# A change to a kernel

A Trainium2 kernel in raw Bass. Each change is traced through the code before it is run; then its result is given, and at the end why.

## The inputs

From the reference program:

~~~python
D_MODEL = 1024
BATCH = 1
SEQ = 128
DEPTH = 2
DEC_BATCH = 1
DEC_SEQ = 512
PAST_LEN = 128
GRID_W = 64
HEAD_DIM = 64
MLA_HEADS = 6
MLA_Q_LORA = 256
MLA_KV_LORA = 128
MLA_NOPE = 64
MLA_ROPE = 32
MLA_V = 64
NA_HEADS = 4
NA_WIN_ROWS = 8
NA_WIN_COLS = 16
GQA_HEADS = 6
GQA_KV_HEADS = 2
MIX_W = MLA_HEADS * MLA_V + NA_HEADS * HEAD_DIM + GQA_HEADS * HEAD_DIM
D_FF = -(-8 * D_MODEL // (3 * 256)) * 256
ROPE_THETA = 10000.0
Q_BLOCK = 128
EPS = 1e-6
NEG_INF = -1e30
OFF_CKV = MLA_Q_LORA
OFF_KROPE = OFF_CKV + MLA_KV_LORA
OFF_NA = OFF_KROPE + MLA_ROPE
OFF_GQA = OFF_NA + 3 * NA_HEADS * HEAD_DIM
OFF_GK = OFF_GQA + GQA_HEADS * HEAD_DIM
OFF_GV = OFF_GK + GQA_KV_HEADS * HEAD_DIM
IN_COLS = OFF_GV + GQA_KV_HEADS * HEAD_DIM
kernel_name = 'hybrid_mla_natten_gqa_diffusion_step'
~~~

The reference program's inputs, by name, type and shape:

~~~text
x_prompt: float32 [1, 128, 1024]
x_sample: float32 [1, 512, 1024]
cache_mla_ckv: float32 [1, 2, 128, 128]
cache_mla_krope: float32 [1, 2, 128, 32]
cache_na_k: float32 [1, 2, 128, 4, 64]
cache_na_v: float32 [1, 2, 128, 4, 64]
cache_gqa_k: float32 [1, 2, 128, 2, 64]
cache_gqa_v: float32 [1, 2, 128, 2, 64]
c: float32 [1, 1024]
c_ctx: float32 [1024]
w_ada: float32 [2, 1024, 6144]
b_ada: float32 [2, 6144]
norm_mix_g: float32 [2, 1024]
norm_ffn_g: float32 [2, 1024]
w_in: float32 [2, 1024, 1824]
mla_q_norm_g: float32 [2, 256]
mla_kv_norm_g: float32 [2, 128]
w_q_up: float32 [2, 256, 576]
w_kv_up: float32 [2, 128, 768]
na_rpb: float32 [2, 4, 15, 31]
gqa_q_norm_g: float32 [2, 64]
gqa_k_norm_g: float32 [2, 64]
w_out: float32 [2, 1024, 1024]
w_gate: float32 [2, 1024, 2816]
w_up: float32 [2, 1024, 2816]
w_down: float32 [2, 2816, 1024]
final_norm_g: float32 [1024]
~~~

## The kernel

This version passes the check below. Parts that the changes do not touch are left out, as marked.

~~~python
from contextlib import ExitStack
import concourse.bass as bass
from concourse import mybir
F32 = mybir.dt.float32
F32R = mybir.dt.float32r
ALU = mybir.AluOpType
ACT = mybir.ActivationFunctionType
AX = mybir.AxisListType
P = 128
DM = 1024
KD = DM // P
LAT, CTX, T = 512, 128, 640
HALF = T // 2
NT = T // P
DEPTH = 2
EPS = 1e-6
GRID_W, ROWS = 64, 8
OFF_CKV, OFF_KR, OFF_G = 256, 384, 416
G_K = OFF_G + 384
G_V = OFF_G + 512
OFF_NA = G_V + 128
NA_Q, NA_K, NA_V = OFF_NA, OFF_NA + 256, OFF_NA + 512
IN_COLS = OFF_NA + 768
G_CHUNKS = 4
IC = 6
ICW = IN_COLS // IC
QW = 576
FB = 2816 // 256
NADA = 48
ADA1 = 16
RING1, RING2, RING3 = 8, 3, 7
BY_PE = 4
FIRST = list(range(BY_PE, ADA1))
GATE = list(range(40, NADA))
GATE_AT = [0, 0, 0, 0, 1, 2, 3, 4, 4]
GATE_LATE = GATE[GATE_AT[-1]:]
REST = list(range(ADA1, GATE[0]))
REST_AT = [0, 0, 5, 10, 15, 20, 24]
AHEAD = [list(range(NADA * b // (FB - 1), NADA * (b + 1) // (FB - 1))) for b in range(FB - 1)] + [[]]
HF_DVE = (0, 4, 7)
NORM_BANK = [5, 3, 1, 3, 1]
POOLED = 5
KEYS = 768
WIN = 713
MLA_SCALE = 96.0 ** -0.5
HD_SCALE = 0.125
HEADS = [("na", h) for h in range(4)] + [("mla", h) for h in range(6)] + [("gqa", h) for h in range(6)]
PAIR_TILE = [3, 4, 0, 1, 2, 5, 6, 7]
NH = len(HEADS)
NP = NH // 2
UNITS = 5 * NH
TS = 5 * NH + NP
NA_M = [(0, 1), (0, 2), (1, 3), (2, 3)]
NA_OFF = [0, 256, 640, 1024]
NA_COLS = 1280
def na_range(m):
    if m == 4:
        return 0, 3
    ns = [n for n in range(4) if NA_M[n][0] <= m <= NA_M[n][1]]
    return ns[0], ns[-1]
def key_slot(g):
    kind, h = HEADS[g]
    return (h // 3, h % 3 == 0) if kind == "gqa" else (g % 2, True)
def prep_steps(g):
    kind, h = HEADS[g]
    if kind == "mla":
        s = [("Qa", g), ("Ka", g), ("QKb", g)]
        if h < 2:
            s.append(("Kpe", g))
        return s
    return [("Ka", g), ("Qa", g), ("Qb", g)] if key_slot(g)[1] else [("Qa", g), ("Qb", g)]
def schedule():
    def before_bank7(g):
        steps = [("BM", g)] if HEADS[g][0] == "na" else []
        return steps + [("C", g)]
    slots = 5 * NH + 7
    extra = [[] for _ in range(2 * slots)]
    def spread(steps, first, count):
        for n, st in enumerate(steps):
            extra[2 * first + n * 2 * count // len(steps)].append(st)
# ... lines 81 to 125 left out
SCHED = schedule()
HEAD0 = [("M",) + s for s in prep_steps(0)]
MISC = [s[1:] for s in HEAD0 + SCHED if s[0] == "M"]
MISC_AT = {s: n for n, s in enumerate(MISC)}
NM = len(MISC)
T_AT = {s: n for n, s in enumerate([s for s in SCHED if s[0] in ("T", "TP")])}
S_AT = {s: n for n, s in enumerate([s for s in SCHED if s[0] == "S"])}
NV = 5
LATE_G = 3
def misc_bank(what, g):
    return {"Qa": 4, "Qb": 5}.get(what, 7) if g == 0 else 7
def latent_bank(e):
    return {0: 1, 1: 3, 2: 6, 3: 1}[e]
def query_bank(n):
    return 1 + 2 * (n % 2)
def kind_of_pair(pair):
    return HEADS[2 * pair][0]
def v_at(pair):
    return pair if pair < 2 else pair - 3
def last_t_of(g):
    return T_AT[("T", g, 4)]
def build(nc, a, out):
    ctx = ExitStack()
    with ctx:
        def sem(name):
            return ctx.enter_context(nc.semaphore(name))
        def sb(name, shape, dt=F32, scope=ctx):
            return scope.enter_context(nc.sbuf_tensor(name, shape, dt))
# ... lines 154 to 156 left out
        still = sb("still", [P, 512], F32R, s0)
        s0.close()
        ada_w = sb("ada_w", [P, 2, DM])
        mod = sb("mod", [P, DEPTH, NADA, 2])
        coef = sb("coef", [P, 2, KD, 2])
        rstd = sb("rstd", [P, T])
# ... lines 163 to 165 left out
        warm = sb("warm", [P, 1])
        b_ada = sb("b_ada", [P, DEPTH, NADA])
        norm_g = sb("norm_g", [P, DEPTH, 2, KD])
        fin_g = sb("fin_g", [P, KD])
# ... lines 170 to 240 left out
        K = sb("K", [P, 2, 2, KEYS], F32R)
        Q = sb("Q", [P, 2, 2, T], F32R)
# ... lines 243 to 245 left out
        V = sb("V", [P, 2, 2, 6, 192], F32R)
        ztmp = sb("ztmp", [P, 512])
        wkv_raw = sb("wkv_raw", [P, KEYS])
        ps = ctx.enter_context(nc.psum_tensor("ps", [P, 8, 512], F32))
# ... lines 250 to 341 left out
        dve_own = sem("dve_own")
        dots = sem("dots")
        pool_own = sem("pool_own")
        act_own = sem("act_own")
# ... lines 346 to 350 left out
        XD = KD + FB * KD
        def settled(eng, passed):
            eng.sem_inc(passed, 1)
        block = ctx.enter_context(nc.Block())
        def v_slots(pair, q, t0, n):
            v = V[:, pair % 2, q, t0:t0 + n, :]
            return bass.AP(tensor=v.tensor, offset=v.offset, ap=[list(v.ap[0]), [192, n], [128, 2], [1, 64]])
        def v_sources(g, q):
            kind, h = HEADS[g]
            pair = g // 2
            res = []
            for slot in range(2):
                c0 = NA_V + 64 * (h + slot) if kind == "na" else G_V + 64 * ((h + slot) // 3)
                cc = 64 * (h + slot) if kind == "na" else 64 * ((h + slot) // 3)
                cache = vc_na if kind == "na" else vc_g
                d0 = 128 * slot
                res.append((V[:, pair % 2, q, 0:NT, d0:d0 + 64], z[:, 0:NT, c0:c0 + 64], V[:, pair % 2, 0, 0:NT, d0:d0 + 64]))
                res.append((V[:, pair % 2, q, 5, d0:d0 + 64], cache[:, cc:cc + 64], V[:, pair % 2, 0, 5, d0:d0 + 64]))
            return res
        def ring_of(l, t):
            if l:
                return RING3, t
            if t >= GATE[0]:
                return 2, t - GATE[0]
            return (RING1, t - BY_PE) if t < ADA1 else (RING2, t - ADA1)
        def ada_slot(l, t):
            ring, n = ring_of(l, t)
            slot = n % ring
            if slot < 2:
                where = ada_w[:, slot]
            elif l:
                where = ada_wf[:, slot - 2]
            elif slot < RING2:
                where = ada_wq[:, slot - 2]
            else:
                where = ada_w1[:, slot - RING2]
            return where, ada_in[slot], 16 * (len(slot_users(l, t)) + 1), dot_at(l, t)
        def dot_at(l, t):
            return l * NADA + t - BY_PE
        def slot_users(l, t):
            slot = ring_of(l, t)[1] % ring_of(l, t)[0]
            tiles = [(m, u) for m in range(l + 1) for u in range(0 if m else BY_PE, t if m == l else NADA)]
            return [(m, u) for m, u in tiles if ring_of(m, u)[1] % ring_of(m, u)[0] == slot]
        def pT_at(n, q, c0, c1):
            return pT3[:, q, c0:c1] if n % 3 == 2 else pT[:, n % 3, q, c0:c1]
        def in_flight(u, lag):
            return ([u - lag] if u >= lag else []) + (list(range(UNITS - lag, UNITS)) if u == UNITS - 1 else [])
        def reciprocals(ve, l, u):
            for w in in_flight(u, 2):
                ve.wait_ge(exp_done, l * UNITS + w + 1)
                ve.reciprocal(rinv[:, w:w + 1], rsum[:, w:w + 1]).then_inc(rinv_ready, 1)
        def window(eng, l, h):
            v = a["rpb"][l, h, :]
            src = bass.AP(tensor=v.tensor, offset=v.offset, ap=[[15, 16], [1, 8], [1, WIN]])
            eng.dma_start(win[:, 0:WIN], src).then_inc(win_in if h else win_first, 16)
        def norm_unit(po, l, u):
            g, i = u // 5, u % 5
            kind = HEADS[g][0]
            if i == 4:
                t = probs_p[:, g % 4, :]
            elif kind == "na":
                t = probs[:, g % 2, i, 0:(NA_M[i][1] - NA_M[i][0] + 2) * P]
            else:
                t = probs[:, g % 2, i, :]
            po.wait_ge(rinv_ready, l * UNITS + u + 1)
            po.tensor_scalar(t, t, rinv[:, u:u + 1], 1.0, ALU.mult, ALU.mult).then_inc(p_ready, 1)
        @block.sync
        def _(sp):
            def ada_load(l, t):
                dst, arrived, _, _ = ada_slot(l, t)
                before = slot_users(l, t)
                if before:
                    m, u = before[-1]
                    sp.wait_ge(dots, 2 * dot_at(m, u) + 2)
                sp.dma_start(dst, a["w_adaT"][l, t * P:(t + 1) * P, :]).then_inc(arrived, 16)
            def wi_load(l, c):
                if c >= 2:
                    sp.wait_ge(wi_ready, l * IC + c - 1)
                sp.dma_start(wi_raw[:, c % 2], a["w_in"][l, :, c * ICW:(c + 1) * ICW]
                             .rearrange("(k p) n -> p k n", p=P)).then_inc(wi_in[c % 2], 16)
            for l in range(DEPTH):
                if l == 0:
                    sp.dma_start(silu_c[:], a["cond"].unsqueeze(0).broadcast_to([P, 2, DM])).then_inc(cond_in, 16)
                    sp.dma_start(silu_k[:], a["condT"]).then_inc(cond_k_in, 16)
                    for t in FIRST:
# ... lines 436 to 453 left out
                sp.dma_start(kc_mla[:], a["ckvT"][l]).then_inc(small_in, 16)
                sp.dma_start(kc_pe[64:96, :], a["krT"][l]).then_inc(small_in, 16)
                sp.dma_start(vc_na[:], a["na_v"][l]).then_inc(small_in, 16)
                sp.dma_start(vc_g[:], a["g_v"][l]).then_inc(small_in, 16)
                for c in range(1, IC):
                    if c + 1 < IC:
                        wi_load(l, c + 1)
                    if c == 1:
                        sp.dma_start(wq_raw[:], a["w_q_up"][l].rearrange("(k p) n -> p k n", p=P)).then_inc(wq_in, 16)
                    if l == 0:
                        for t in REST[REST_AT[c]:REST_AT[c + 1]]:
                            ada_load(l, t)
                sp.wait_ge(wq_ready, l + 1)
                sp.dma_start(wkv_raw[:], a["w_kv_up"][l]).then_inc(wkv_in, 16)
                tile = NT - 1
                sp.wait_ge(z_done, l * IC * NT + IC * NT)
                window(sp, l, 0)
                for name, c0, w in (("o_kr", OFF_KR, 32), ("o_nak", NA_K, 256), ("o_nav", NA_V, 256), ("o_gv", G_V, P)):
                    sp.dma_start(out[name][l], z[:, tile, c0:c0 + w]).then_inc(kv_out, 16)
                sp.wait_ge(c_norm, l * NT + NT)
                sp.dma_start(out["o_ckv"][l], z[:, tile, OFF_CKV:OFF_KR]).then_inc(norm_out, 16)
                for s in SCHED:
                    if s[0] == "GZ" and s[1] == NT - 1:
                        sp.wait_ge(g_norm, l * NT + NT)
                        sp.dma_start(out["o_gk"][l], z[:, tile, G_K:G_V]).then_inc(norm_out, 16)
                sp.wait_ge(misc_done, l * NM + NM)
                sp.wait_ge(v_ready, l * NV + NV)
                sp.wait_ge(kv_out, l * 64 + 64)
                sp.wait_ge(norm_out, l * 32 + 32)
                for o in range(KD):
                    if o >= 2:
                        sp.wait_ge(wo_ready, l * KD + o - 1)
                    sp.dma_start(wo_raw[:, o % 2], a["w_out"][l, :, o * P:(o + 1) * P]
                                 .rearrange("(k p) n -> p k n", p=P)).then_inc(wo_in[o % 2], 16)
                    if o == 1:
                        sp.wait_ge(o_ready, l * 2 * NP + 2 * NP)
                        sp.dma_start(gw_raw[:, 0], a["w_gate"][l, :, 0:256].rearrange("(k p) n -> p k n", p=P)).then_inc(gw_in, 16)
                        sp.dma_start(gw_raw[:, 1], a["w_up"][l, :, 0:256].rearrange("(k p) n -> p k n", p=P)).then_inc(gw_in, 16)
                        sp.dma_start(dw_raw[:], a["w_down"][l, 0:256, :].rearrange("(j p) n -> p j n", p=P)).then_inc(dw_in, 16)
                        if l + 1 < DEPTH:
                            sp.dma_start(silu_f[:], a["cond"].unsqueeze(0).broadcast_to([P, 2, DM])).then_inc(cond_in, 16)
                            for t in GATE[:2]:
                                ada_load(l, t)
                    if l == 0 and o >= 2:
                        for t in GATE[2:][GATE_AT[o - 1]:GATE_AT[o]]:
                            ada_load(l, t)
                if l + 1 < DEPTH:
                    sp.wait_ge(y_ps, l * XD + KD)
                    for t in GATE[2:][GATE_AT[KD - 1]:]:
                        ada_load(l, t)
                    for t in AHEAD[0]:
                        ada_load(l + 1, t)
                for b in range(1, FB):
                    sp.wait_ge(gate_ready, 2 * (l * FB + b))
                    sp.wait_ge(up_ready, 2 * (l * FB + b))
                    sp.dma_start(gw_raw[:, 0], a["w_gate"][l, :, b * 256:(b + 1) * 256].rearrange("(k p) n -> p k n", p=P)).then_inc(gw_in, 16)
                    sp.dma_start(gw_raw[:, 1], a["w_up"][l, :, b * 256:(b + 1) * 256].rearrange("(k p) n -> p k n", p=P)).then_inc(gw_in, 16)
                    sp.wait_ge(dw_ready, l * FB + b)
                    sp.dma_start(dw_raw[:], a["w_down"][l, b * 256:(b + 1) * 256, :].rearrange("(j p) n -> p j n", p=P)).then_inc(dw_in, 16)
                    if l + 1 < DEPTH:
                        for t in AHEAD[b]:
                            ada_load(l + 1, t)
            for k in range(KD):
                sp.wait_ge(y_ready, k + 1)
                sp.dma_start(out["o_y"][k * P:(k + 1) * P, :], x[:, k]).then_inc(y_out, 16)
            sp.wait_ge(y_out, 16 * KD)
            sp.wait_ge(kv_out, DEPTH * 64)
            sp.wait_ge(norm_out, DEPTH * 32)
        @block.tensor
        def _(pe):
            def split_mm(dst, lh, ll, rh, rl, start, stop):
                pe.matmul(dst, lh, rh, start=start, stop=False, skip_group_check=True)
                pe.matmul(dst, lh, rl, start=False, stop=False, skip_group_check=True)
                return pe.matmul(dst, ll, rh, start=False, stop=stop, skip_group_check=True)
            def token_sums(n, tile, first, last):
                bank = NORM_BANK[n]
                for t in range(NT):
                    m = pe.matmul(ps[:, bank, 2 * t:2 * t + 2], tile[:, t * P:(t + 1) * P], ones[:, 0:2],
                                  start=first and t == 0, stop=last, skip_group_check=True)
                return m
            def spread_rstd(n):
                pe.wait_ge(rstd5_ready, n + 1)
                for t in range(NT):
                    m = pe.matmul(ps[:, 6 + t // 4, (t % 4) * P:(t % 4 + 1) * P], rstd5[:, t:t + 1].broadcast_to([P, P]), ident[:],
                                  start=True, stop=True, skip_group_check=True)
                m.then_inc(rstd_ready, 1)
            def keep_warm(bank, tile, count):
                for _ in range(count):
                    pe.matmul(ps[:, bank, 0:tile.shape[-1]], tile[:, 0:P], tile, start=True, stop=True, skip_group_check=True)
            def end_norm(n):
                pe.wait_ge(acc_pool, n // 2 * (POOLED - 1))
                pe.wait_ge(x_done, n // 2 * XD - 2)
                token_sums(n, rstd, True, False)
                for k in range(POOLED, KD):
                    pe.wait_ge(sq_ready, n * KD + k + 1)
                    m = token_sums(n, sq4[:, k % 4], False, k == KD - 1)
                m.then_inc(ss_done, 1)
                keep_warm(0, act[:, 0, 0, 0:512], 4)
                spread_rstd(n)
                if n < 2 * DEPTH:
                    pe.wait_ge(wi_ready, n // 2 * IC + 1)
                    keep_warm(5, wi[:, 0, 0, 0, :], 18)
            def keep_busy(bank, count):
                for _ in range(count):
                    pe.matmul(ps[:, bank, :], still[:, 0:P], still[:], start=True, stop=True, skip_group_check=True)
            prev7 = [None]
            def take7(l):
                done, per_layer, n = prev7[0]
                pe.wait_ge(done, l * per_layer + n)
            def misc_step(l, what, g):
                kind, h = HEADS[g]
# ... lines 565 to 568 left out
                if what in ("Qa", "Qb"):
                    if kind == "mla" and g == 4:
                        pe.wait_ge(q_roped, 8 * l + 8)
                    if kind == "gqa" and what == "Qa" and h == 0:
                        pe.wait_ge(g_roped, l * 4 + 4)
                        settled(pe, passed_pe)
                if what == "Qa" or (what == "Ka" and kind != "mla") or what in ("Qb", "QKb"):
                    ts_ = range(4) if what in ("Qa", "Ka") else [4]
                    for t in ts_:
# ... lines 578 to 614 left out
            def latents(l, e):
                if e < 3:
                    for t in range(4):
                        m = pe.transpose(ps[:, latent_bank(e), t * P:(t + 1) * P], z[:, t, e * P:(e + 1) * P], ident[:])
                else:
                    pe.wait_ge(qm_done, l * 2 * NT + 7)
                    for n in range(3):
                        m = pe.transpose(ps[:, latent_bank(e), n * P:(n + 1) * P], z[:, 4, n * P:(n + 1) * P], ident[:])
                m.then_inc(cT_ps, 1)
            def queries(l, n):
                t, j = n // 2, n % 2
                pe.wait_ge(cT_ready, l * 4 + (3 if t < 4 else 4))
                if n == 0:
                    pe.wait_ge(wq_ready, l + 1)
                if n >= 2:
                    pe.wait_ge(qm_done, l * 2 * NT + n - 1)
                for e in range(2):
                    m = split_mm(ps[:, query_bank(n), 0:288], cqT[:, e, 0, t * P:(t + 1) * P], cqT[:, e, 1, t * P:(t + 1) * P],
                                 wq[:, e, 0, j * 288:(j + 1) * 288], wq[:, e, 1, j * 288:(j + 1) * 288], e == 0, e == 1)
                m.then_inc(qm_ps, 1)
            def ada_natural(pair):
                pe.wait_ge(ada_n_in[pair], 16)
                for t in range(2 * pair, 2 * pair + 2):
                    for k in range(KD):
                        m = pe.matmul(ps[:, 3, 2 * t:2 * t + 2], ada_n[:, pair, k, (t % 2) * P:(t % 2 + 1) * P], silu_k[:, k],
                                      start=t == 0 and k == 0, stop=k == KD - 1, skip_group_check=True)
                m.then_inc(ada_n_ps, 1)
# ... lines 642 to 688 left out
                def flush(keep):
                    while len(pending) > keep:
                        pending.pop(0)()
# ... lines 692 to 772 left out
                        def pvp(pair=pair, n=n):
                            pe.wait_ge(pT_ready, l * TS + n + 1)
                            take7(l)
                            for slot in range(2):
                                lh, ll = (V[:, pair % 2, q, 4, 64 * slot:64 * slot + P] for q in range(2))
                                c0, c1 = slot * P, (slot + 1) * P
                                m = split_mm(ps[:, 7, 0:P], lh, ll, pT_at(n, 0, c0, c1), pT_at(n, 1, c0, c1),
                                             slot == 0, slot == 1)
                            m.then_inc(pv_done, 1)
                            prev7[0] = (o_ready, 2 * NP, 2 * pair + 2)
# ... lines 783 to 812 left out
                def gate_up(j, w, hf_, k):
                    cols = slice(hf_ * HALF, (hf_ + 1) * HALF)
                    return split_mm(ps[:, 4 * j + 2 * w + hf_, 0:HALF], gw[:, w, 0, k, j * P:(j + 1) * P],
                                    gw[:, w, 1, k, j * P:(j + 1) * P], hT[:, k, 0, cols], hT[:, k, 1, cols],
                                    k == 0, k == KD - 1)
# ... lines 818 to 833 left out
                def ffn_block(b, first):
                    if first:
                        first_gate_up()
                    for j in () if first else range(2):
                        for w in range(2):
                            pe.wait_ge(x_done, l * XD + 1 + KD + b * KD - 3 + 2 * j + w)
                            pe.wait_ge(up_ready if w else gate_ready, 2 * (l * FB + b) + j + 1)
                            for hf_ in range(2):
                                for k in range(KD):
                                    m = gate_up(j, w, hf_, k)
                                m.then_inc(gu_ps, 1)
                    base = (l * FB + b) * 4
                    def down(o, j, hf_):
                        cols = slice(hf_ * HALF, (hf_ + 1) * HALF)
                        return split_mm(ps[:, 2 * (o % 4) + hf_, 0:HALF], dw[:, 0, j, o * P:(o + 1) * P],
                                        dw[:, 1, j, o * P:(o + 1) * P], act[:, j, 0, cols], act[:, j, 1, cols],
                                        j == 0, j == 1)
                    pe.wait_ge(dw_ready, l * FB + b + 1)
                    pe.wait_ge(act_ready, base + 3)
                    for o in range(3):
                        if o == 2:
                            pe.wait_ge(sl_ready, base + 4)
                        for hf_ in range(2):
                            down(o, 0, hf_)
                    pe.wait_ge(act_ready, base + 4)
                    for o in range(3):
                        down(o, 1, 0)
                    pe.wait_ge(act_ready, base + 5)
                    for o in range(3):
                        down(o, 1, 1).then_inc(y_ps, 1)
                    for o in range(3, KD):
                        if o >= 4:
                            pe.wait_ge(x_done, l * XD + 1 + KD + b * KD + o - 3)
                        for hf_ in range(2):
                            for j in range(2):
                                m = down(o, j, hf_)
                        m.then_inc(y_ps, 1)
# ... lines 871 to 875 left out
        def _(sc):
            def square(n, x_first, k):
                sc.wait_ge(x_done, x_first + k)
                if n % 2:
                    if k >= 2:
                        sc.wait_ge(acc_dve, n // 2 * (KD - 2) + max(1, k - 2))
                    dst = sq[:, k % 2]
                else:
                    if k >= 4:
                        sc.wait_ge(acc_pool, (n // 2 - 1) * (POOLED - 1) + max(1, k - 4))
                    dst = sq4[:, k % 4]
                sc.activation(dst, x[:, k], ACT.Square).then_inc(sq_ready, 1)
            def wi_split(l, c):
                sc.wait_ge(wi_in[c % 2], 16 * (l * (IC // 2) + c // 2 + 1))
                if c >= 2:
                    sc.wait_ge(z_ps, l * IC * NT + (c - 1) * NT)
                sc.activation(wi[:, c % 2, 0], wi_raw[:, c % 2], ACT.Copy).then_inc(wi_hi, 1)
            def rms(n):
                sc.wait_ge(ss_done, n + 1)
                sums = ps[:, NORM_BANK[n], 0:2 * NT].rearrange("p (t a) -> p t a", a=2)[:, :, 0]
                sc.activation(rms5[:], sums, ACT.Sqrt, scale=1.0 / DM, bias=eps[:]).then_inc(rms_ready, 1)
            def modulated(l, nrm):
# ... lines 898 to 900 left out
                for k in range(KD):
# ... lines 902 to 905 left out
                    for q, (c0, c1) in enumerate(((0, LAT), (LAT, T))):
                        i = sc.activation(out[:, c0:c1], tn[:, k % 2, c0:c1], ACT.Identity,
                                          bias=mod[:, l, 24 * nrm + k, q:q + 1], scale=coef[:, nrm, k, q:q + 1])
                    if k in HF_DVE:
                        i.then_inc(h_hi, 1)
# ... lines 911 to 915 left out
            def cached_keys(l, g):
                kind, h = HEADS[g]
                gb, (kb, new_keys) = g % 2, key_slot(g)
                if g >= 2:
                    sc.wait_ge(s_ready, l * UNITS + 5 * (g - 1))
                if kind == "na":
                    sc.activation(K[:, kb, 0, LAT:640], kc_na[:, h, :], ACT.Copy).then_inc(kc_hi, 1)
                elif kind == "gqa" and new_keys:
                    sc.activation(K[:, kb, 0, LAT:640], kc_g[:, h // 3, :], ACT.Copy).then_inc(kc_hi, 1)
                elif kind == "mla" and h < 2:
                    sc.activation(K[64:96, kb, 0, LAT:640], kc_pe[64:96, :], ACT.Copy).then_inc(kc_hi, 1)
# ... lines 927 to 970 left out
            def queries_out(l, n):
                t, j = n // 2, n % 2
                sc.wait_ge(qm_ps, l * 2 * NT + n + 1)
                sc.activation(qm[:, t, j * 288:(j + 1) * 288], ps[:, query_bank(n), 0:288], ACT.Copy).then_inc(qm_done, 1)
# ... lines 975 to 994 left out
            for l in range(DEPTH):
                if l == 0:
# ... lines 997 to 999 left out
                    sc.activation(silu_k[:], silu_k[:], ACT.Silu).then_inc(silu_k_done, 1)
                    for dst, src in ((b_ada, a["b_ada"]), (norm_g, a["norm_g"]), (ident, a["ident"]), (fin_g, a["fin_g"]),
                                     (qn_g, a["qn_g"]), (rope, a["rope"]), (mask, a["mask"])):
                        sc.dma_start(dst[:], src).then_inc(const_in, 16)
# ... lines 1004 to 1011 left out
                def g_square(t, squares):
                    if t:
                        sc.wait_ge(gstat, l * NT + t)
                    sc.activation(squares, z[:, t, OFF_G:G_V], ACT.Square).then_inc(gsq, 1)
                def g_rms():
                    sc.wait_ge(cstat_ms, 2 * l + 2)
                    sc.activation(stat[:, :, 2:10], stat[:, :, 2:10], ACT.Sqrt).then_inc(cstat_rms, 1)
# ... lines 1019 to 1116 left out
                def gw_split(b, j):
                    cols = slice(j * P, (j + 1) * P)
                    for w in range(2):
                        sc.activation(gw[:, w, 0, :, cols], gw_raw[:, w, :, cols], ACT.Copy).then_inc(gw_hi, 1)
# ... lines 1121 to 1128 left out
                def ffn_block(b, last):
                    base = (l * FB + b) * 4
                    for j in range(2):
                        for hf_ in range(2):
                            sc.wait_ge(gu_ps, base * 2 + 4 * j + hf_ + 1)
                            sc.activation(sl[:, hf_], ps[:, 4 * j + hf_, 0:HALF], ACT.Silu).then_inc(sl_ready, 1)
                        if j == 0:
                            sc.wait_ge(dw_in, 16 * (l * FB + b) + 16)
                            sc.wait_ge(y_ps, l * XD + KD + b * KD)
                            sc.activation(dw[:, 0], dw_raw[:], ACT.Copy).then_inc(dw_hi, 1)
                        for hf_ in range(2):
                            sc.wait_ge(mm_ready, base + 2 * j + hf_ + 1)
                            sc.activation(act[:, j, 0, hf_ * HALF:(hf_ + 1) * HALF], mm[:, hf_], ACT.Copy).then_inc(act_hi, 1)
                        if not last:
                            if j == 0:
                                sc.wait_ge(gw_in, 32 * (l * FB + b) + 64)
                            sc.wait_ge(gu_ps, base * 2 + 4 * j + 4)
                            gw_split(b + 1, j)
# ... lines 1147 to 1158 left out
        def _(ve):
            def f(t):
                return t.bitcast(F32)
            def lo(dst, src, hi):
                return ve.tensor_tensor(dst, src, f(hi), ALU.subtract)
            def ada(l, t):
                w, arrived, count, n = ada_slot(l, t)
                ve.wait_ge(arrived, count)
                for q in range(2):
                    own = 2 * n + q
                    if l == 0 and t not in GATE_LATE:
                        banks = ps[:, 6:8, :] if t in REST else ps[:, 0:2, :]
                        junk, after, c = banks.rearrange("p a b -> p (a b)"), own, silu_c if t < GATE[0] else silu_f
                    else:
                        junk, after, c = junk_f[:, q], own - 1, silu_f
                    if after:
                        ve.wait_ge(dots, after)
                    i = ve.scalar_tensor_tensor(out=junk, in0=w, scalar=1.0, in1=c[:, q], op0=ALU.mult,
                                                op1=ALU.mult, accum_out=mod[:, l, t, q:q + 1])
                    i.then_inc(dots, 1)
            def ada_bias(l, t0, t1):
                ve.wait_ge(dots, 2 * dot_at(l, t1))
                ve.tensor_tensor(mod[:, l, t0:t1, :], mod[:, l, t0:t1, :],
                                 b_ada[:, l, t0:t1].unsqueeze(2).broadcast_to([P, t1 - t0, 2]), ALU.add).then_inc(ada_done, 1)
            def coefs(l, nrm):
                t0 = 24 * nrm + 8
                ve.wait_ge(ada_done, 2 * l + nrm + 1)
                ve.scalar_tensor_tensor(out=coef[:, nrm], in0=mod[:, l, t0:t0 + KD, :], scalar=1.0,
                                        in1=norm_g[:, l, nrm, :].unsqueeze(2).broadcast_to([P, KD, 2]),
                                        op0=ALU.add, op1=ALU.mult).then_inc(coef_done, 1)
            def add_square(l, k):
                ve.wait_ge(sq_ready, (2 * l + 1) * KD + k + 1)
                if k == 1:
                    ve.tensor_tensor(rstd[:], sq[:, 0], sq[:, 1], ALU.add).then_inc(acc_dve, 1)
                elif k >= 2:
                    ve.wait_ge(acc_dve, l * (KD - 2) + k - 1)
                    ve.tensor_tensor(rstd[:], rstd[:], sq[:, k % 2], ALU.add).then_inc(acc_dve, 1)
            def wi_split(l, c):
                ve.wait_ge(wi_hi, l * IC + c + 1)
                lo(wi[:, c % 2, 1], wi_raw[:, c % 2], wi[:, c % 2, 0]).then_inc(wi_ready, 1)
            def inverse(n):
                ve.wait_ge(rms_ready, n + 1)
                ve.reciprocal(rstd5[:], rms5[:]).then_inc(rstd5_ready, 1)
            def spread():
                return ps[:, 6:8, :].rearrange("p a b -> p (a b)")[:, 0:T]
            def modulated(l, nrm):
# ... lines 1205 to 1208 left out
                for k in range(KD + 1):
                    if k < KD:
# ... lines 1211 to 1213 left out
                        if k in HF_DVE:
# ... lines 1215 to 1218 left out
                            for q, (c0, c1) in enumerate(((0, LAT), (LAT, T))):
                                i = ve.tensor_scalar(hf[:, k % 2, c0:c1], tn[:, k % 2, c0:c1], coef[:, nrm, k, q:q + 1],
                                                     mod[:, l, 24 * nrm + k, q:q + 1], ALU.mult, ALU.add)
                            i.then_inc(hf_dve, 1)
                    if k >= 1:
# ... lines 1224 to 1227 left out
            def residual(l, y, o, banks, part):
                ve.wait_ge(y_ps, y)
                for hf_, c0, c1, q in ((0, 0, HALF, 0), (1, HALF, LAT, 0), (1, LAT, T, 1)):
                    s0 = c0 - hf_ * HALF
                    i = ve.scalar_tensor_tensor(out=x[:, o, c0:c1], in0=ps[:, banks + hf_, s0:s0 + c1 - c0],
                                                scalar=mod[:, l, part * KD + o, q:q + 1], in1=x[:, o, c0:c1],
                                                op0=ALU.mult, op1=ALU.add)
                i.then_inc(x_done, 1)
            def cached_keys(l, g):
# ... lines 1237 to 1246 left out
                ve.wait_ge(kc_hi, l * 8 + n + 1)
                if kind == "gqa" or kind == "na" and h < 2:
                    ve.memset(K[64:P, kb, 1, :].bitcast(F32), 0.0)
                lo(K[r, kb, 1, LAT:640], src, K[r, kb, 0, LAT:640])
# ... lines 1251 to 1297 left out
            for l in range(DEPTH):
                if l == 0:
                    ve.wait_ge(silu_done, 1)
                    for t in FIRST[:9]:
                        ada(l, t)
                inverse(2 * l)
                if l == 0:
                    for t in FIRST[9:]:
                        ada(l, t)
                def g_sum(t, squares):
                    ve.wait_ge(gsq, l * NT + t + 1)
                    ve.tensor_reduce(stat[:, t, 2:10], squares.rearrange("p (h d) -> p h d", h=8), AX.X, ALU.add).then_inc(gstat, 1)
                def g_mean():
                    ve.wait_ge(gstat, l * NT + NT)
                    ve.tensor_scalar(stat[:, :, 2:10], stat[:, :, 2:10], 1.0 / 64, EPS, ALU.mult, ALU.add).then_inc(cstat_ms, 1)
                def g_scale(t):
                    zg = z[:, t, OFF_G:G_V].rearrange("p (h d) -> p h d", h=8)
                    if t == 0:
                        ve.wait_ge(cstat_rms, 2 * l + 2)
                        ve.reciprocal(stat[:, :, 2:10], stat[:, :, 2:10]).then_inc(cstat, 1)
                        ve.wait_ge(cstat, 2 * l + 2)
                    ve.tensor_tensor(zg, zg, stat[:, t, 2:10].unsqueeze(2).broadcast_to([P, 8, 64]), ALU.mult).then_inc(dve_own, 1)
                    ve.wait_ge(dve_own, l * NT + t + 1)
                    ve.tensor_tensor(z[:, t, OFF_G:G_V], z[:, t, OFF_G:G_V], g8[:], ALU.mult).then_inc(g_norm, 1)
                if l == 0:
                    wi_split(l, 0)
                if l == 0:
                    ve.wait_ge(const_in, 16 * 7)
                    ve.wait_ge(ada_n_ps, BY_PE // 2)
                    ve.tensor_tensor(mod[:, 0, 0:BY_PE, :], ps[:, 3, 0:2 * BY_PE].rearrange("p (t q) -> p t q", q=2),
                                     b_ada[:, 0, 0:BY_PE].unsqueeze(2).broadcast_to([P, BY_PE, 2]), ALU.add)
                    ada_bias(l, BY_PE, ADA1)
                    coefs(l, 0)
                modulated(l, 0)
                for c in range(1, IC):
                    wi_split(l, c)
                    if c == IC - 1:
                        ve.wait_ge(act_own, (l + 1) * 2 * NT)
                        ve.tensor_scalar(stat[:, :, 0:1], stat[:, :, 0:1], 1.0 / 256, EPS, ALU.mult, ALU.add)
                        ve.tensor_scalar(stat[:, :, 1:2], stat[:, :, 1:2], 1.0 / P, EPS, ALU.mult, ALU.add).then_inc(cstat_ms, 1)
                        if l:
                            for t in range(NT):
                                g_sum(t, rstd[:, 0:512])
                            g_mean()
                    if l == 0:
                        for t in REST[REST_AT[c]:REST_AT[c + 1]]:
                            ada(l, t)
                    if c == 4:
                        ve.wait_ge(wqk_hi, 3 * l + 1)
# ... lines 1347 to 1358 left out
                if l == 0:
                    ada_bias(l, ADA1, GATE[0])
                    coefs(l, 1)
                cached_keys(l, 0)
                for what, g in MISC[:3]:
                    misc_lo_part(l, what, g)
                for s in SCHED:
                    if s[0] == "S":
# ... lines 1367 to 1373 left out
                        elif kind == "na":
                            w = (NA_M[i][1] - NA_M[i][0] + 1) * P
                            ve.wait_ge(bias_ready, l * 16 + 4 * g + i + 1)
                            ve.tensor_tensor(ps[:, bk, 0:w], ps[:, bk, 0:w], bias_h[:, g % 2, NA_OFF[i]:NA_OFF[i] + w],
                                             ALU.add).then_inc(biased, 1)
                            ve.wait_ge(biased, l * 16 + 4 * g + i + 1)
                            src = ps[:, bk, 0:w + P]
# ... lines 1381 to 1394 left out
                    elif s[0] in ("OL", "OP"):
# ... lines 1396 to 1398 left out
                        lo(hT[:, o, 1, c0:c1], ps[:, bank, 0:c1 - c0], hT[:, o, 0, c0:c1]).then_inc(o_ready, 1)
                    elif s[0] == "CL" or s[0] == "CT":
                        latents_lo(l, s[1])
                    elif s[0] == "C":
# ... lines 1403 to 1415 left out
                        ve.wait_ge(v_hi, l * NV + v_at(g // 2) + 1)
                        for dst, src, hi in v_sources(g, 1):
                            i = lo(dst, src, hi)
                        i.then_inc(v_ready, 1)
                    elif s[0] == "GZ" and l == 0:
                        g_scale(s[1])
                for o in range(KD):
                    ve.wait_ge(wo_hi, l * KD + o + 1)
                    lo(wo[:, o % 2, 1], wo_raw[:, o % 2], wo[:, o % 2, 0]).then_inc(wo_ready, 1)
                    if o >= 1:
                        residual(l, l * XD + o, o - 1, 2 + 2 * ((o - 1) % 3), 2)
                    if o >= 4:
                        add_square(l, o - 3)
                    if l == 0:
                        if o == 3:
                            ve.wait_ge(silu_done, 2)
                        for t in GATE[GATE_AT[o]:GATE_AT[o + 1]]:
                            ada(l, t)
                def gate_lo(b, j):
                    cols = slice(j * P, (j + 1) * P)
                    ve.wait_ge(gw_hi, 4 * (l * FB + b) + 2 * j + 1)
                    lo(gw[:, 0, 1, :, cols], gw_raw[:, 0, :, cols], gw[:, 0, 0, :, cols]).then_inc(gate_ready, 1)
                def up_lo(b, j):
                    cols = slice(j * P, (j + 1) * P)
                    ve.wait_ge(gw_hi, 4 * (l * FB + b) + 2 * j + 2)
                    lo(gw[:, 1, 1, :, cols], gw_raw[:, 1, :, cols], gw[:, 1, 0, :, cols]).then_inc(up_ready, 1)
                def down_lo(b):
                    ve.wait_ge(dw_hi, l * FB + b + 1)
                    lo(dw[:, 1], dw_raw[:], dw[:, 0]).then_inc(dw_ready, 1)
                gate_lo(0, 0)
                gate_lo(0, 1)
                add_square(l, 5)
                add_square(l, 6)
                residual(l, l * XD + KD, KD - 1, 2 + 2 * ((KD - 1) % 3), 2)
                up_lo(0, 0)
                up_lo(0, 1)
                inverse(2 * l + 1)
                modulated(l, 1)
                def ffn_block(b, last):
                    base = (l * FB + b) * 4
                    def gated(j, hf_):
                        ve.wait_ge(sl_ready, base + 2 * j + hf_ + 1)
                        ve.wait_ge(gu_ps, base * 2 + 4 * j + 2 + hf_ + 1)
                        ve.wait_ge(act_ready, base + (hf_ + 1 if j else 0) + 1)
                        ve.tensor_tensor(mm[:, hf_], sl[:, hf_], ps[:, 4 * j + 2 + hf_, 0:HALF], ALU.mult).then_inc(mm_ready, 1)
                    def act_lo(j, hf_):
                        ve.wait_ge(act_hi, base + 2 * j + hf_ + 1)
                        cols = slice(hf_ * HALF, (hf_ + 1) * HALF)
                        lo(act[:, j, 1, cols], mm[:, hf_], act[:, j, 0, cols]).then_inc(act_ready, 1)
                    ahead = AHEAD[b] if l + 1 < DEPTH else []
                    if l == 0 and b == 0:
                        for t in GATE_LATE:
                            ada(l, t)
                        ve.wait_ge(dots, 2 * dot_at(0, NADA - 1) + 2)
                        ve.tensor_tensor(mod[:, 0, GATE[0]:NADA, :], mod[:, 0, GATE[0]:NADA, :],
                                         b_ada[:, 0, GATE[0]:NADA].unsqueeze(2).broadcast_to([P, KD, 2]), ALU.add)
                    for j in range(2):
                        for t in ahead[2 * j:2 * j + 2] if l or b else ():
                            ada(l + 1, t)
                        gated(j, 0)
                        gated(j, 1)
                        act_lo(j, 0)
                        act_lo(j, 1)
                        if j == 0:
                            down_lo(b)
                        if not last:
                            gate_lo(b + 1, j)
                            up_lo(b + 1, j)
                    for o in range(KD):
                        residual(l, l * XD + KD + b * KD + o + 1, o, 2 * (o % 4), 5)
                    for t in ahead[4:] if l or b else ahead:
                        ada(l + 1, t)
                for b in range(FB):
                    ffn_block(b, b == FB - 1)
                if l + 1 < DEPTH:
                    ada_bias(l + 1, 0, ADA1)
                    coefs(l + 1, 0)
                    ada_bias(l + 1, ADA1, NADA)
                    coefs(l + 1, 1)
                    wi_split(l + 1, 0)
            inverse(2 * DEPTH)
            ve.wait_ge(rstd_ready, 2 * DEPTH + 1)
            for k in range(KD):
                ve.scalar_tensor_tensor(out=x[:, k], in0=x[:, k], scalar=fin_g[:, k:k + 1], in1=spread(),
                                        op0=ALU.mult, op1=ALU.mult).then_inc(y_ready, 1)
        @block.gpsimd
        def _(po):
            def rotate(own, n, d, view, cos, sin, tmp):
                w = d // 4
                halves = view.rearrange("p h (a b w) -> p h a b w", a=2, b=2)
                s4 = sin.rearrange("p (a b w) -> p a b w", a=2, b=2)
                t4 = tmp.rearrange("p h (a b w) -> p h a b w", a=2, b=2)
                for b in range(2):
                    po.tensor_tensor(t4[:, :, :, b, :], halves[:, :, :, 1 - b, :],
                                     s4[:, :, b, :].unsqueeze(1).broadcast_to([P, n, 2, w]), ALU.mult).then_inc(pool_own, 1)
                po.wait_ge(pool_own, own + 2)
                po.tensor_tensor(view, view, cos.unsqueeze(1).broadcast_to([P, n, d]), ALU.mult).then_inc(pool_own, 1)
                po.wait_ge(pool_own, own + 3)
                return po.tensor_tensor(view, view, tmp, ALU.add)
            OWN = 3 * 12
            po.memset(ones[:], 1.0).then_inc(ones_set, 1)
            po.memset(eps[:], EPS).then_inc(ones_set, 1)
            def add_squares(l):
                for k in range(1, POOLED):
                    po.wait_ge(sq_ready, (2 * l + 2) * KD + k + 1)
                    if k == 1:
                        po.tensor_tensor(rstd[:], sq4[:, 0], sq4[:, 1], ALU.add).then_inc(acc_pool, 1)
                    else:
                        po.wait_ge(acc_pool, l * (POOLED - 1) + k - 1)
                        po.tensor_tensor(rstd[:], rstd[:], sq4[:, k % 4], ALU.add).then_inc(acc_pool, 1)
            for l in range(DEPTH):
                def g_rotate(t, turn):
                    po.wait_ge(g_norm, l * NT + t + 1)
                    view = z[:, t, OFF_G:G_V].rearrange("p (h d) -> p h d", h=8)
                    tmp = turn.rearrange("p (h d) -> p h d", h=8)
                    if t:
                        po.wait_ge(g_roped, l * 4 + t)
                    rotate(l * OWN + (24 if l == 0 or t >= LATE_G else 0) + 3 * t, 8, 64, view, rope[:, t, 0, 0:64], rope[:, t, 1, 0:64], tmp).then_inc(g_roped, 1)
                    po.wait_ge(g_roped, l * 4 + t + 1)
                def value_zeros(half):
                    zeros = V[:, half, 0, 0, 64:P].bitcast(F32)
                    po.memset(bass.AP(tensor=zeros.tensor, offset=zeros.offset, ap=[list(zeros.ap[0]), [192, 12], [1, 64]]),
                              0.0).then_inc(vz_done, 1)
                po.wait_ge(dots, 2 * dot_at(l, NADA - 1 if l else REST[-1]) + 2)
                po.memset(still[:].bitcast(F32), 0.0).then_inc(still_set, 1)
                if l:
# ... lines 1542 to 1547 left out
                for s in SCHED:
                    if s[0] == "BM":
# ... lines 1550 to 1556 left out
                        for n in range(4):
# ... lines 1558 to 1564 left out
                            po.tensor_tensor(bias_h[:, h % 2, c0:c0 + cols * ROWS].rearrange("p (c r) -> p c r", r=ROWS), src,
                                             mask[:, c0 // ROWS:c0 // ROWS + cols].unsqueeze(2).broadcast_to([P, cols, ROWS]),
                                             ALU.add).then_inc(bias_ready, 1)
                        if h + 1 < 4:
                            po.wait_ge(bias_ready, l * 16 + 4 * h + 4)
                            window(po, l, h + 1)
                    elif s[0] in ("KR", "QR"):
# ... lines 1572 to 1576 left out
                        if s[0] == "KR":
                            n, view = 1, z[:, t, OFF_KR:OFF_G].unsqueeze(1)
                        else:
                            n, view = 6, qm[:, t, :].rearrange("p (h d) -> p h d", h=6)[:, :, 64:96]
# ... lines 1581 to 1597 left out
    def table(d):
        ax = d // 2
        inv = np.float32(10000.0) ** (-np.arange(0, ax, 2, dtype=np.float32) / np.float32(ax))
        ar, ac = row[:, None] * inv, col[:, None] * inv
        ang = np.concatenate([ar, ar, ac, ac], axis=-1).astype(np.float32)
        sign = np.repeat(np.array([-1, 1, -1, 1], np.float32), d // 4)
        return np.cos(ang), np.sin(ang) * sign
# ... lines 1605 to 1615 left out
    return rope, mask, np.eye(P, dtype=np.float32)
def kernel(**inputs):
# ... lines 1618 to 1627 left out
    arrays = {
# ... lines 1629 to 1631 left out
        "w_ada_first": g["w_ada"][0, :, :BY_PE * P],
        "b_ada": feat(g["b_ada"]).transpose(2, 0, 1),
        "norm_g": np.stack([feat(g["norm_mix_g"]), feat(g["norm_ffn_g"])], 1).transpose(3, 0, 1, 2),
        "fin_g": feat(g["final_norm_g"]).T,
        "qn_g": feat(g["mla_q_norm_g"]).transpose(2, 0, 1),
        "kv_g": g["mla_kv_norm_g"],
        "g8": np.concatenate([np.tile(g["gqa_q_norm_g"], (1, 6)), np.tile(g["gqa_k_norm_g"], (1, 2))], 1),
# ... lines 1639 to 1653 left out
    a = {k: nc.dram_tensor("in_" + k, v.shape, F32, kind="ExternalInput").ap() for k, v in arrays.items()}
    o = {k: nc.dram_tensor("out_" + k, s, F32, kind="ExternalOutput").ap() for k, s in outs.items()}
# ... lines 1656 to 1664 left out
~~~

## The check

Each version is built for the chip and then run in the instruction-level simulator with its race detector on. The run must end, and the outputs must be finite and agree with the reference within bounds. A version can fail by a data race, a semaphore race, a deadlock, NaN or inf, wrong values, a read of memory that it has not written, or a refusal by the build. The simulator fills memory that was never written with NaN and refuses most reads of bytes that still belong to an earlier tile. The race detector takes semaphore waits and drains, with what follows from them, as order. Queue order serves between TensorE's matmuls and transposes, except in the row-tile case below; on another engine it does not order a compute instruction's write after an earlier compute instruction's read, whatever the distance. It also counts as data races, when nothing orders them, two engines on one PSUM bank and 32-partition quadrant, reads included; two matmuls from different row tiles of one tiling mode into one bank and quadrant; and two Pool instructions in which different Q7 cores both read or both write the same 16 partitions, the cores being counted from each operand's start partition. A wait on an engine's compute instruction covers its earlier compute instructions. Most reads of SBUF or PSUM bytes last written under another tensor's name are refused, padding included.

## Change 1, to the kernel above

~~~diff
--- before.py
+++ after.py
@@ -501,7 +501,7 @@
                     sp.wait_ge(y_ps, l * XD + KD)
                     for t in GATE[2:][GATE_AT[KD - 1]:]:
                         ada_load(l, t)
-                    for t in AHEAD[0]:
+                    for t in AHEAD[0] if l else ():
                         ada_load(l + 1, t)
                 for b in range(1, FB):
                     sp.wait_ge(gate_ready, 2 * (l * FB + b))
@@ -511,7 +511,7 @@
                     sp.wait_ge(dw_ready, l * FB + b)
                     sp.dma_start(dw_raw[:], a["w_down"][l, b * 256:(b + 1) * 256, :].rearrange("(j p) n -> p j n", p=P)).then_inc(dw_in, 16)
                     if l + 1 < DEPTH:
-                        for t in AHEAD[b]:
+                        for t in AHEAD[0] + AHEAD[1] if l == 0 and b == 1 else AHEAD[b]:
                             ada_load(l + 1, t)
             for k in range(KD):
                 sp.wait_ge(y_ready, k + 1)
@@ -1463,15 +1463,14 @@
                         cols = slice(hf_ * HALF, (hf_ + 1) * HALF)
                         lo(act[:, j, 1, cols], mm[:, hf_], act[:, j, 0, cols]).then_inc(act_ready, 1)
                     ahead = AHEAD[b] if l + 1 < DEPTH else []
-                    if l == 0 and b == 0:
-                        for t in GATE_LATE:
-                            ada(l, t)
-                        ve.wait_ge(dots, 2 * dot_at(0, NADA - 1) + 2)
-                        ve.tensor_tensor(mod[:, 0, GATE[0]:NADA, :], mod[:, 0, GATE[0]:NADA, :],
-                                         b_ada[:, 0, GATE[0]:NADA].unsqueeze(2).broadcast_to([P, KD, 2]), ALU.add)
+                    late = l == 0 and b == 0
                     for j in range(2):
-                        for t in ahead[2 * j:2 * j + 2] if l or b else ():
-                            ada(l + 1, t)
+                        for t in GATE_LATE[2 * j:2 * j + 2] if late else ahead[2 * j:2 * j + 2]:
+                            ada(0 if late else l + 1, t)
+                        if late and j == 1:
+                            ve.wait_ge(dots, 2 * dot_at(0, NADA - 1) + 2)
+                            ve.tensor_tensor(mod[:, 0, GATE[0]:NADA, :], mod[:, 0, GATE[0]:NADA, :],
+                                             b_ada[:, 0, GATE[0]:NADA].unsqueeze(2).broadcast_to([P, KD, 2]), ALU.add)
                         gated(j, 0)
                         gated(j, 1)
                         act_lo(j, 0)
@@ -1483,7 +1482,7 @@
                             up_lo(b + 1, j)
                     for o in range(KD):
                         residual(l, l * XD + KD + b * KD + o + 1, o, 2 * (o % 4), 5)
-                    for t in ahead[4:] if l or b else ahead:
+                    for t in ahead if late else ahead[4:]:
                         ada(l + 1, t)
                 for b in range(FB):
                     ffn_block(b, b == FB - 1)
~~~

### Trace

**Step 1. The diff, hunk by hunk.**
- SP hunk 1: `AHEAD[0]` becomes `AHEAD[0] if l else ()`. It touches the loads of layer 1 tiles 0 to 3, `ada_in[0..3]`, and waits on `dots`.
- SP hunk 2: at l=0, b=1 the loaded list becomes `AHEAD[0] + AHEAD[1]`, issued after the b=1 `gw_raw` and `dw_raw` loads.
- DVE hunk 3: the `GATE_LATE` dots and the bias add over `mod[:, 0, 40:48]` move from the top of block 0 into the j loop. It touches `mod`, `junk_f`, `silu_f`, `ada_w` and `dots`.
- DVE hunk 4: the trailing list is `ahead if late else ahead[4:]`.

**Step 2. Lists by hand.** `GATE` is 40..47 and `GATE_AT[-1]` is 4, so `GATE_LATE` is 44, 45, 46, 47. `AHEAD[0]` is 0..3, since 48*1//10 = 4. `AHEAD[1]` is 4..8, `AHEAD[2]` is 9..13, `AHEAD[9]` is 43..47, and `AHEAD[10]` is empty. Hunk 1 sits under `if l + 1 < DEPTH`, so only l=0 reaches it and its list is always empty. In hunk 2 the conditional binds looser than `+`, so l=0, b=1 gives 0..8 and b=2 gives 9..13. Each layer 1 tile is still loaded once, in ascending order.

**Step 3. Does the DVE still run the dots in index order?** `dots` thresholds assume that order. In block 0, j=0 runs 44, 45 (indices 40, 41), j=1 runs 46, 47 (42, 43), and the tail runs `ahead` = 0..3 of layer 1 (44..47). Block 1 has `late` false, so j=0 runs 4, 5, j=1 runs 6, 7, and the tail runs 8. Block 2 runs 9, 10, then 11, 12, then 13. For l=1 `late` is false and `ahead` is empty, so nothing runs. The old code's `if l or b` only excluded l=0, b=0, which is what `late` names. The order is unchanged.

**Step 4. Dot waits in block 0.** `ada(0, 44)` has own = 80 and takes the `junk_f` branch, waiting `dots` >= 79. That count is reached by dots before it. `ada(0, 46)` with q=0 has own = 84 and waits 83, which completes the previous writer of `junk_f[:, 0]` (own 82). The bias add waits 2*43+2 = 88, the count after tile 47's second dot. All of `mod[:, 0, 40:48]`'s accumulations are then complete, so its in-place add reads finished data.

**Step 5. Is the bias add ordered before the residual reads?** It carries no increment, and `residual(..., 5)` reads `mod[:, 0, 40+o]` as a pointer scalar. The Trainium skill's VectorE page says that the pipeline flush alone does not make a same-engine read-after-write safe, so a semaphore chain is needed. `act_lo(1, 1)` follows the add on the DVE and increments `act_ready` to 5 (thresholds are base plus one, with the initial increment out of the printed lines). The PE waits `act_ready, base + 5` before `down(o, 1, 1).then_inc(y_ps, 1)`. The o=0 residual waits `y_ps` 9, from that instruction, and later residuals wait on more. A wait on `act_lo(1, 1)` covers earlier DVE instructions, the moved add included. The chain holds with the add at j=1 because `act_lo(1, 1)` is still behind it.

**Step 6. Does any other reader need the gate columns sooner?** `modulated` of norm 1 reads `mod` from 24+k, up to 31, and `coefs` from 32 to 39. The mixer residuals use part 2, columns 16..23. Only part 5 residuals read 40..47, and they come after both j trips.

**Step 7. SP against DVE: can they block each other?** SP loads 44 at o=6 (waits for tile 42, dotted at DVE o=5) and 45 at o=7 (waits for tile 43, DVE o=6). After `y_ps` >= 8 it loads 46, waiting `dots` >= 2*40+2 = 82, and 47, waiting 84. Those are met by `ada(0, 44)` and `ada(0, 45)` at the top of j=0, which need only tiles already requested.

Next SP waits `gate_ready` 2 and `up_ready` 2, both incremented by `gate_lo(0, 1)` and `up_lo(0, 1)` before the block, and issues the b=1 gate and up loads, so `gw_in` reaches 64. On the DVE, `gate_lo(1, 0)` in j=0 waits `gw_hi` 5, from ACT's `gw_split(1, 0)`, which waits `gw_in` 64. Had `AHEAD[0]` stayed before these loads, tile 0's load would wait for dot 46, which now follows `gate_lo(1, 0)`: a cycle. Hunk 1 removes exactly that wait from the path.

**Step 8. The rest of SP's b=1 trip.** `dw_ready` >= 1 comes from `down_lo(0)` in j=0, before `gate_lo(1, 0)`. Layer 1 tile 0 is in slot 0 of ring 7, whose previous user is (0, 46), so SP waits `dots` 86. Tile 1 waits for (0, 47), 88. Both come at the start of j=1 and need only loads 46 and 47, already issued. Tiles 2..6 are in slots 2..6; their earlier users are layer 0 tiles of the RING1 or RING2 phase (slot 2: tile 39), long finished. Tile 7 returns to slot 0 and waits for (1, 0), `dots` 90, and tile 8 waits 92. Those dots run at block 0's tail after the residuals, whose `y_ps` needs nothing further from SP. The b=2 weight loads come after that and are first needed in block 1's j=0, behind the tail on the DVE. There is no cycle.

**Step 9. Middle and last trips.** At b=5 SP loads 24..27 and the DVE dots 24, 25 / 26, 27 with an empty tail. Tile 27 reuses slot 6 after tile 20, which was dotted in block 4. At b=9 SP loads 43..47 and the DVE consumes them in block 9. At b=10 both lists are empty. Neither side changed here.

**Step 10. Overwrite and counter races in the earlier b=1 loads.** These loads no longer have `dots` 86 and 88 in front of them. `gw_raw` readers for b=0 are ACT's `gw_split` and the DVE subtractions; `gate_ready` 2 and `up_ready` 2 cover the DVE ones, and those followed `gw_hi` 3 and 4, which cover ACT's. `dw_raw` is guarded by `dw_ready` 1, after `dw_hi` 1. The `gw_in` and `dw_in` increments therefore follow the waits on the preceding counts. For `ada_in[slot]`, each load follows the dot that waited for the previous arrival.

**Step 11. Buffers of the moved dots.** Tiles 46 and 47 sit in `ada_w`, and `junk_f` and `silu_f` are already used after this point by the layer 1 dots. Their declarations are left out, but the moved span is followed by further uses of the same names in block 0's tail. No PSUM is used for `GATE_LATE`, so no bank conflict with the running matmuls arises. `ada_wf` loads move later and remain after `y_ps` >= 8.

**Step 12. Left-out lines.** `first_gate_up`, `modulated` and the initial `act_ready` increment are partly or wholly left out.

**Step 13. Weighing.** No fault was found. The riskiest new access is the unsignalled bias add to `mod[:, 0, 40:48]` in j=1, closed by `act_lo(1, 1)` through `pe.wait_ge(act_ready, base + 5)` to `y_ps`. The riskiest wait is SP's before tile 0, closed by its place after the b=1 weight loads. The forecast is a pass.

Verdict before the run: it passes the check (chance of passing: 95 in 100).

### Result

The version passed the check. It also gave the right result on a Trainium2 chip.

## Why change 1 passed

A near version deadlocked:

~~~text
DeadlockException: Deadlock detected!
simulate(): machine quiescent with 43 timeline(s) still parked — deadlock:
  core 0 I-11164: parked on SemWait { wait: SyncWait { sync_type: semaphore, id: 192, ant_name: Some("gw_hi"), wait_mode: sem_ge_imm, wait_value: Some(5), wait_reg: None }, receive_overhead_ns: 7 }
  core 0 I-14132: parked on SemWait { wait: SyncWait { sync_type: semaphore, id: 121, ant_name: Some("sq_ready"), wait_mode: sem_ge_imm, wait_value: Some(18), wait_reg: None }, receive_overhead_ns: 35 }
[cut]
~~~

From that version to this one:

~~~diff
--- before.py
+++ after.py
@@ -502,5 +502,5 @@
                     for t in GATE[2:][GATE_AT[KD - 1]:]:
                         ada_load(l, t)
-                    for t in AHEAD[0]:
+                    for t in AHEAD[0] if l else ():
                         ada_load(l + 1, t)
                 for b in range(1, FB):
@@ -512,5 +512,5 @@
                     sp.dma_start(dw_raw[:], a["w_down"][l, b * 256:(b + 1) * 256, :].rearrange("(j p) n -> p j n", p=P)).then_inc(dw_in, 16)
                     if l + 1 < DEPTH:
-                        for t in AHEAD[b]:
+                        for t in AHEAD[0] + AHEAD[1] if l == 0 and b == 1 else AHEAD[b]:
                             ada_load(l + 1, t)
             for k in range(KD):
~~~

The rule comes from the code: each engine runs its queue in order, so a wait on `dots` must not stand in front of a load that those dots themselves need. Layer 1 tile 0 sits in slot 0 of its ring after layer 0 tile 46, so its load waits for `dots` 2*42+2 = 86. The change moves tile 46's dots to j=1 of block 0, behind `gate_lo(1, 0)` of j=0.

In the near version `for t in AHEAD[0]:` still preceded the b=1 weight loads. SP waited for 86. `gate_lo(b + 1, j)` waited for `gw_hi` 5, ACT's `gw_split(1, 0)` waited for `gw_in` 64, and that count needed the b=1 loads behind SP's wait. The message shows `gw_hi` with `wait_value: Some(5)`, likely `gate_lo(1, 0)`. The park on `sq_ready` 18 is likely Pool's `add_squares(0)` at k=1, a consequence. The SP park is not in the printed part.

In this version the list before the loop is empty at l=0, and `AHEAD[0] + AHEAD[1]` follows the b=1 weight loads. `gw_in` reaches 64, j=0 ends, and tiles 46 and 47 bring `dots` to 88. Before the change all of `GATE_LATE` ran ahead of `gate_lo(1, 0)`, so the early loads were safe. The moved bias add stays ahead of `act_lo(1, 1)`, which the part 5 residuals reach through `act_ready` 5 and `y_ps` 9.

The trace in hindsight. The forecast was right. Step 7 decided it: it derived the cycle that would arise had `AHEAD[0]` stayed before the weight loads, which is the one the near version's run met at `gw_hi` 5. Step 8 closed the same question for the new place with `dots` 86, 88, 90 and 92, all of which recount. Step 5 rested in part on the left-out first increment of `act_ready`, step 6 on the partly left-out `modulated`, and step 11 on left-out declarations. The pass settles those doubts for the simulator, and the correct chip run agrees with it.

To carry over. When work on one engine is moved later past a wait for a weight load, recount every ring-slot wait on the DMA queue that needs that work, and check that none stands before the load itself.
